# A change to a kernel

A Trainium2 kernel in raw Bass. Each change is traced through the code before it is run; then its result is given, and at the end why.

## The inputs

From the reference program:

~~~python
D_MODEL = 1024
BATCH = 1
SEQ = 256
DEPTH = 4
N_MIXERS = 3
EPS = 1e-6
SB_HEAD_DIM = 64
SB_HEADS = D_MODEL // SB_HEAD_DIM
Q_BLOCK = 128
CHUNK = 128
SG_WIDTH = D_MODEL
SG_GROUPS = 8
SG_HEAD_DIM = SG_WIDTH // SG_GROUPS
SSM_GROUP = 16
SSM_GROUPS = D_MODEL // SSM_GROUP
SSM_STATE = 64
DT_MIN = 1e-3
DT_MAX = 1e-1
D_FF = 2816
CONV_K = 3
N_A = (DEPTH + 2) // 3
N_B = (DEPTH + 1) // 3
N_C = DEPTH // 3
DEPTH_2 = 1
HEAD_DIM = 64
ROPE_DIM = HEAD_DIM // 4
ROPE_THETA = 500000.0
NORM_EPS = 1e-6
ATTN_SCALE = HEAD_DIM ** -0.5
NSA_HEADS = 8
NSA_GROUPS = 2
NSA_REP = NSA_HEADS // NSA_GROUPS
CMP_LEN = 32
CMP_STRIDE = 16
CMP_HIDDEN = 256
SEL_BLOCK = 64
SEL_TOPN = 8
WINDOW = 512
WIN_QBLOCK = 128
NSA_QCHUNK = 64
MOBA_HEADS = 8
MOBA_BLOCK = 256
MOBA_TOPK = 3
MOBA_QCHUNK = 16
PAD_MULT = 256
D_FF_2 = ((-(-8 * D_MODEL // 3)) + 255) // 256 * 256
PLE_DIM = 256
IN_COLS = sum(IN_SPLITS)
IN_CUTS = tuple(int(c) for c in np.cumsum(IN_SPLITS)[:-1])
def setup_inputs(seed=0):
    out = dict(first_inputs(seed))
    for name, value in second_inputs(seed + 1).items():
        if name != "x":
            out[name + "_2"] = value
    return out
def setup_inputs(seed=0):
    import zlib
    import numpy as np
    out = dict(_drawn_inputs(seed))
    spreads = {}
    factors = {'sg_norm_g': 2.926,
     'ssm_lam_re': 8.0,
     'ssm_log_dt': 2.749,
     'ssm_b_re': 3.601,
     'ssm_b_im': 3.583,
     'ssm_c_re': 3.63,
     'ssm_c_im': 3.501,
     'ffn_conv_b': 4.392,
     'nsa_q_gain_2': 6.33,
     'nsa_kc_gain_2': 8.0,
     'nsa_ks_gain_2': 8.0,
     'nsa_kw_gain_2': 8.0,
     'nsa_pe_k_2': 8.0,
     'nsa_pe_v_2': 3.957,
     'moba_q_gain_2': 6.347,
     'moba_k_gain_2': 7.138,
     'g_ple_2': 3.645}
    for name, (base, spread) in spreads.items():
        noise = np.random.default_rng([zlib.crc32(name.encode()), seed]).standard_normal(out[name].shape)
        drawn = base * np.exp(spread * noise) if base else spread * noise
        out[name] = __import__('jax').numpy.asarray(drawn.astype(out[name].dtype))
    for name, factor in factors.items():
        out[name] = (out[name] * factor).astype(out[name].dtype)
    return out
~~~

## The kernel

This version passes the check below. Parts that the changes do not touch are left out, as marked.

~~~python
from contextlib import ExitStack
import numpy as np
import concourse.bass as bass
from concourse import mybir
ALU = mybir.AluOpType
ACT_F = mybir.ActivationFunctionType
AX = mybir.AxisListType
F32 = mybir.dt.float32
F32R = mybir.dt.float32r
I32 = mybir.dt.int32
P = 128
T = 256
# ... lines 13 to 22 left out
SEMAPHORE = {name: of for of, names in {
# ... lines 24 to 31 left out
    "norm_dve": ("part", "scaled", "x_norm", "fn", "fn_sum"),
    "rstd_pool": ("rstd", "fn_rstd", "vg_rstd", "turn_rstd", "kc_rstd", "heads_scaled", "rope_pool", "rope_pool2", "rope_pool3", "rope_moba", "rope_nsa"),
# ... lines 34 to 45 left out
    "resid_dve": ("x_half", "x_new"),
    "ple_dve": ("pg_prod", "x_out"),
    "ple_act": ("pj", "pg_sig"),
# ... lines 49 to 56 left out
class Signals:
    def __init__(self):
        self.handle, self.count, self.value, self.final = {}, {}, {}, False
    def up(self, name, *key, by=1):
        of = SEMAPHORE.get(name, name)
        n = self.count.get(of, 0) + by
        self.count[of] = n
        assert self.value.get((name, key), n if self.final else None) == (n if self.final else None), (name, key)
        self.value[name, key] = n
        return self.handle.get(of), by
    def on(self, name, *key):
        return SEMAPHORE.get(name, name), self.value[name, key] if self.final else 0
# ... lines 69 to 71 left out
    def then_inc(self, sem, by):
        return self
NOP = Nop()
class Eng:
    def __init__(self, e, sig):
        self.e, self.sig, self.seen = e, sig, {}
    def wait_ge(self, name, value):
        if self.e is not None and self.seen.get(name, 0) < value:
            self.seen[name] = value
            self.e.wait_ge(self.sig.handle[name], value)
# ... lines 82 to 85 left out
    def activation(self, *a, **k):
        return NOP if self.e is None else self.e.activation(*a, **k)
# ... lines 88 to 91 left out
    def tensor_scalar(self, *a, **k):
        return NOP if self.e is None else self.e.tensor_scalar(*a, **k)
# ... lines 94 to 125 left out
def weight_plan(A):
# ... lines 127 to 141 left out
        up, dn = (A["ffn_w_up"][l], A["ffn_w_down"][l]) if l < 4 else (A["w_ffn_in_2"][0], A["w_ffn_out_2"][0])
# ... lines 143 to 145 left out
                    tile(("up", l, s, blk), rows(up, 0, 8, s * DFF + blk * 256, s * DFF + (blk + 1) * 256), 8, 256)
# ... lines 147 to 162 left out
    def second():
# ... lines 164 to 176 left out
        for i in range(4):
            tile(("proj", "second", i), rows(A["w_out_2"][0], i * 256, 2, 0, D), 2, D)
    def ple():
        tile(("pp",), rows(A["w_ple_proj_2"][0], 0, 2, 0, D), 2, D)
        for c in range(4):
            tile(("pg", c), rows(A["w_ple_gate_2"][0], 0, 8, c * 256, (c + 1) * 256), 8, 256)
    stick("stick0", 0), ffn(0), gating(), ffn(1), s5(), ffn(2), stick("stick1", 1), ffn(3), second(), ffn(4), ple()
# ... lines 184 to 186 left out
class Net:
    def __init__(self, nc, A, out, stack):
        self.nc, self.A, self.out = nc, A, out
        self.sig = Signals()
        self.up, self.on = self.sig.up, self.sig.on
# ... lines 192 to 197 left out
        self.xh = sb("xh", [P, KT, T], F32R)
        self.xl = sb("xl", [P, KT, T], F32R)
        self.oh = sb("oh", [P, KT, T], F32R)
        self.ol = sb("ol", [P, KT, T], F32R)
# ... lines 202 to 213 left out
        self.B = [stack.enter_context(nc.psum_tensor(f"ps{i}", [P, 512], F32)) for i in range(8)]
# ... lines 215 to 222 left out
    def small(self, name, n):
        if name not in self.smalls:
            self.smalls[name] = self.sm[:, self.sm_used:self.sm_used + n]
            self.sm_used += n
            assert self.sm_used <= 640
        return self.smalls[name]
# ... lines 229 to 242 left out
    def cut_hi(self, ac, key, ahead=NHL - 1):
# ... lines 244 to 259 left out
    def cut_lo(self, dv, key, ahead=NHL - 1):
        last = min(self.index[key] + ahead, len(self.plan) - 1)
        while self.lo_done <= last:
            i = self.lo_done
            _, _, k, n = self.plan[i]
            s = slice(0, k * n)
            if i == 0:
                dv.wait_ge(*self.on("hi_first"))
                dv.tensor_tensor(self.wlo[0][:, 0:1024], self.raw[0][:, 0:1024], self.whi[0][:, 0:1024].bitcast(F32),
                                 ALU.subtract).then_inc(*self.up("lo_first"))
                s = slice(1024, 2048)
            dv.wait_ge(*self.on("hi", i))
            dv.tensor_tensor(self.wlo[i % NHL][:, s], self.raw[i % NRAW][:, s], self.whi[i % NHL][:, s].bitcast(F32),
                             ALU.subtract).then_inc(*self.up("lo", i))
            self.lo_done += 1
# ... lines 275 to 282 left out
    def mm3(self, pe, o, ah, al, bh, bl, first, last):
        pe.matmul(o, ah, bh, start=first, stop=False)
        pe.matmul(o, ah, bl, start=False, stop=False)
        return pe.matmul(o, al, bh, start=False, stop=last)
    def feat_major(self, pe, w, m, nk, o, ah, al, k0=0, ol_of=None):
        for k in range(nk):
            if ol_of is not None:
                pe.wait_ge(*self.on("ol", ol_of, k0 + k))
            ins = self.mm3(pe, o, w[0][:, k, m * P:(m + 1) * P], w[1][:, k, m * P:(m + 1) * P], ah[:, k0 + k, :], al[:, k0 + k, :],
                           k == 0, k == nk - 1)
        return ins
    def feat_major_pair(self, pe, w, bank, st):
        for k in range(KT):
            if st in self.RAW and k == 2:
                self.raw_turn_pe(pe, st, 1, 1)
            pe.wait_ge(*self.on("xl", st, k))
            if st == "stick0" and k == 4:
                pe.wait_ge(*self.on("lo", 0))
            for m in range(2):
                o, c = bank[:, m * 256:(m + 1) * 256], slice(m * P, (m + 1) * P)
                pe.matmul(o, w[0][:, k, c], self.xh[:, k, :], start=k == m == 0, stop=False, skip_group_check=True)
                pe.matmul(o, w[0][:, k, c], self.xl[:, k, :], start=False, stop=False, skip_group_check=True)
                ins = pe.matmul(o, w[1][:, k, c], self.xh[:, k, :], start=False, stop=k == KT - 1, skip_group_check=True)
        return ins
    def tok_major(self, pe, w, nk, k0, nK, ah, al, outs, n, xl_of=None):
        for k in range(nk):
            if xl_of is not None:
                pe.wait_ge(*self.on("xl", xl_of, max(k0 + k, 1)))
            for t in range(2):
                for j in range(len(outs[t])):
                    ts = slice(t * P, (t + 1) * P)
                    ins = self.mm3(pe, outs[t][j], ah[:, k0 + k, ts], al[:, k0 + k, ts], w[0][:, k, j * n:(j + 1) * n],
                                   w[1][:, k, j * n:(j + 1) * n], k0 + k == 0, k0 + k == nK - 1)
        return ins
    def into_residual(self, pe, w, k0, key, st, first, final):
        outs = [[self.B[4 + 2 * t + j][:, :] for j in range(2)] for t in range(2)]
        hi, lo = (self.xh, self.xl) if st == "second" else (self.oh, self.ol)
        def part(k, t, j):
            return self.mm3(pe, outs[t][j], hi[:, k0 + k, t * P:(t + 1) * P], lo[:, k0 + k, t * P:(t + 1) * P],
                            w[0][:, k, j * 512:(j + 1) * 512], w[1][:, k, j * 512:(j + 1) * 512], first and k == 0, final and k == 1)
        if final and st in self.RAW_AFTER:
            nxt = self.RAW_AFTER[st]
            for t, j in ((0, 0), (1, 0), (0, 1), (1, 1)):
                if t == j == 1:
                    pe.wait_ge(*self.on("x_new", nxt, 1, 0))
                    for tt in range(2):
                        self.raw_turn_pe(pe, nxt, tt, 0)
# ... lines 330 to 337 left out
                for j in range(2):
                    part(0, t, j)
                    ins = part(1, t, j)
                    if (t, j) != (1, 1):
                        ins.then_inc(*self.up("sum", st, t, j))
            ins.then_inc(*self.up("tile", *key))
            return
        for k in range(2):
            for t in range(2):
                for j in range(2):
                    ins = part(k, t, j)
        ins.then_inc(*self.up("tile", *key))
    def add_residual(self, dv, st, nxt, key):
        if nxt in self.RAW:
            for t, j in ((0, 0), (1, 0), (0, 1), (1, 1)):
                xs, b = self.x[:, t, j * 512:(j + 1) * 512], self.B[4 + 2 * t + j]
                if t == j == 1:
# ... lines 355 to 360 stand in the diff
            for j in range(2):
                xs, b = self.x[:, t, j * 512:(j + 1) * 512], self.B[4 + 2 * t + j]
                if (t, j) == (1, 1):
                    if nxt != "second":
                        self.sums_dve(dv, nxt, 0)
                    self.diag_dve(dv, nxt, 0)
                    dv.wait_ge(*self.on("tile", *key))
                    dv.tensor_tensor(xs[:, 0:256], b[:, 0:256], xs[:, 0:256], ALU.add).then_inc(*self.up("x_half", nxt))
                    dv.tensor_tensor(xs[:, 256:512], b[:, 256:512], xs[:, 256:512], ALU.add).then_inc(*self.up("x_new", nxt, 1, 1))
                else:
                    dv.wait_ge(*self.on("sum", st, t, j))
                    dv.tensor_tensor(xs, b[:, :], xs, ALU.add).then_inc(*self.up("x_new", nxt, t, j))
                    if nxt == "second" and (t, j) == (0, 1):
                        self.final_sums_dve(dv, 0)
        self.rstd(dv, nxt, 1)
    def rstd(self, dv, st, t):
        if st == "second":
# ... lines 378 to 381 left out
    def out_proj_pe(self, pe, st, i, more=()):
# ... lines 383 to 386 left out
        for k in (i,) if st == "second" else (2 * i, 2 * i + 1):
            pe.wait_ge(*self.on("ol", st, k))
# ... lines 389 to 395 left out
        po.wait_ge(*self.on("const", "nones"))
        po.affine_select(out=self.ntri[:, :], in_=self.nones[:, :], compare_op=ALU.is_ge, fill=0.0, base=0,
                         pattern=[[-1, P]], channel_multiplier=1).then_inc(*self.up("const", "ntri"))
        po.memset(self.hpi[:, :], float(np.pi / 2)).then_inc(*self.up("const", "hpi"))
        po.memset(self.mhalf[:, :], -0.5).then_inc(*self.up("const", "mhalf"))
    def setup_sp(self, sp):
        xin = self.A["x"].rearrange("b (t p) d -> p (b t) d", p=P)
        for j in range(2):
            for t in range(2):
                c = slice(j * 512, (j + 1) * 512)
                sp.dma_start(self.x[:, t, c], xin[:, t, c]).then_inc(*self.up(f"x_in{t}{j}", by=16))
        pst = self.ar[:, 0:P]
        sp.dma_start(pst[0:64, :], self.A["norm_g"].rearrange("a b (k p) -> (a b k) p", p=P)).then_inc(*self.up("gains_in", by=16))
    def gains_pe(self, pe):
        pe.wait_ge(*self.on("gains_in"))
        pe.wait_ge(*self.on("const", "ident"))
        pe.transpose(self.B[0][:, 0:64], self.ar[0:64, 0:P], self.ident[0:64, 0:64]).then_inc(*self.up("gains_turned"))
# ... lines 413 to 422 stand in the diff
            b, c = self.raw_at(st, kt)
            ins = pe.transpose(b[:, c + t * P:c + (t + 1) * P], self.x[:, t, kt * P:(kt + 1) * P], self.ident[:, :])
            if t:
                ins.then_inc(*self.up("x_turned", st, kt))
    def raw_high_act(self, ac, st, j):
        for kt in range(4 * j, 4 * j + 4):
            b, c = self.raw_at(st, kt)
            ac.wait_ge(*self.on("x_turned", st, kt | 1))
            ac.activation(self.xh[:, kt, :], b[:, c:c + 256], ACT_F.Copy, scale=self.gcol(self.RAW[st] + kt)).then_inc(*self.up("xh", st, kt))
    def raw_low_dve(self, dv, st, j):
        for kt in range(4 * j, 4 * j + 4):
            b, c = self.raw_at(st, kt)
            dv.wait_ge(*self.on("xh", st, kt | 1))
            dv.scalar_tensor_tensor(self.xl[:, kt, :], b[:, c:c + 256], self.gcol(self.RAW[st] + kt), self.xh[:, kt, :].bitcast(F32),
                                    ALU.mult, ALU.subtract).then_inc(*self.up("xl", st, kt))
    def raw_act(self, ac, st):
        ss = self.small("ss" + st, 5)
        ac.wait_ge(*self.on("gains2" if self.RAW[st] >= 64 else "gains"))
        def squares(t, j):
            c = slice(j * 512, (j + 1) * 512)
            ac.wait_ge(*self.on("x_new", st, t, j))
            ac.activation(self.jk[:, t, c], self.x[:, t, c], ACT_F.Square, accum_out=ss[:, 2 * t + j:2 * t + j + 1]).then_inc(*self.up("squared", st, t, j))
        self.raw_high_act(ac, st, 0)
        squares(0, 0)
        squares(1, 0)
        squares(0, 1)
        self.raw_high_act(ac, st, 1)
        squares(1, 1)
    def raw_sums_dve(self, dv, st):
        ss, rs = self.small("ss" + st, 5), self.small("rs" + st, 6)
        dv.wait_ge(*self.on("squared", st, 1, 1))
        for t in range(2):
            dv.tensor_scalar(rs[:, 2 + t:3 + t], ss[:, 2 * t:2 * t + 1], ss[:, 2 * t + 1:2 * t + 2], D * EPS, ALU.add, ALU.add).then_inc(*self.up("part", st, t))
    def raw_diag_dve(self, dv, st):
        rs, dg = self.small("rs" + st, 6), self.diag(st)
        for t in range(2):
            dv.wait_ge(*self.on("rstd", st, t))
            dv.tensor_scalar(dg[:, t, :], self.ident[:, :], rs[:, t:t + 1], -32.0, ALU.mult, ALU.mult).then_inc(*self.up("scaled", st, t))
    def raw_scale_pe(self, pe, st):
        for t in range(2):
            pe.wait_ge(*self.on("scaled", st, t))
            ins = pe.matmul(self.B[3][:, t * P:(t + 1) * P], self.nones[:, :], self.diag(st)[:, t, :], start=True, stop=True)
        ins.then_inc(*self.up("r_turned", st))
# ... lines 466 to 472 stand in the diff
        banks = self.norm_banks(st)
        n = KT // len(banks)
        return self.B[banks[kt // n]], (kt % n) * 256
    def bank_read(self, st, b):
        if st == "ffn2":
            return (b % 4) // 2, 1 - b // 4
        return ((b - 4) // 2, b % 2) if b >= 4 else None
    def diag(self, st):
        return carve(self.ar, 2048, 2, P) if st == "second" else carve(self.ar, 8192, 2, P)
    def wait_x(self, e, st, t, j, half=False):
        if st == "stick0":
            e.wait_ge(*self.on(f"x_in{t}{j}"))
        elif half:
            e.wait_ge(*self.on("x_half", st))
        else:
            e.wait_ge(*self.on("x_new", st, t, j))
    def norm_act(self, ac, st, gcol, more=None):
        ss = self.small("ss" + st, 5)
        if st == "s5":
            ac.wait_ge(*self.on("s5_e", 3, 1))
        for t in range(2):
            for j in range(2):
                last = t == j == 1
                c = slice(j * 512, 768 if last else (j + 1) * 512)
                self.wait_x(ac, st, t, j, last)
                ac.activation(self.jk[:, t, c], self.x[:, t, c], ACT_F.Square,
                              accum_out=ss[:, 2 * t + j:2 * t + j + 1]).then_inc(*self.up("squared", st, t, j))
        if st == "second":
            self.wait_x(ac, st, 1, 1)
            ac.activation(self.jk[:, 1, 768:1024], self.x[:, 1, 768:1024], ACT_F.Square, accum_out=ss[:, 4:5]).then_inc(*self.up("squared", st, 1, 2))
        if more:
            more()
        self.turned_act(ac, st, gcol)
    def turned_act(self, ac, st, gcol):
# ... lines 507 to 510 left out
        for kt in range(KT):
            b, c = self.turned_at(st, kt)
            ac.wait_ge(*self.on("x_turned", st, kt // n))
            ac.activation(self.xh[:, kt, :], b[:, c:c + 256], ACT_F.Copy, scale=self.gcol(gcol + kt)).then_inc(*self.up("xh", st, kt))
    def sums_dve(self, dv, st, t):
        ss, rs = self.small("ss" + st, 5), self.small("rs" + st, 6)
        if t == 0:
            dv.wait_ge(*self.on("squared", st, 0, 1))
            dv.tensor_scalar(rs[:, 2:3], ss[:, 0:1], ss[:, 1:2], D * EPS, ALU.add, ALU.add).then_inc(*self.up("part", st, 0))
        else:
            xb = self.x[:, 1, 768:1024]
            dv.wait_ge(*self.on("squared", st, 1, 0))
            dv.tensor_scalar(rs[:, 4:5], ss[:, 2:3], D * EPS, None, ALU.add)
# ... lines 524 to 527 left out
            dv.tensor_scalar(rs[:, 3:4], ss[:, 4:5], ss[:, 3:4], rs[:, 4:5], ALU.add, ALU.add).then_inc(*self.up("part", st, 1))
    def diag_dve(self, dv, st, t):
        rs, dg = self.small("rs" + st, 6), self.diag(st)
        dv.wait_ge(*self.on("rstd", st, t))
        if st == "stick0":
            dv.wait_ge(*self.on("const", "ident"))
        dv.tensor_scalar(dg[:, t, :], self.ident[:, :], rs[:, t:t + 1], 32.0, ALU.mult, ALU.mult).then_inc(*self.up("scaled", st, t))
    def rstd_pool(self, po, st):
        rs = self.small("rs" + st, 6)
        for t in range(2):
# ... lines 538 to 540 left out
            po.tensor_tensor(rs[:, t:t + 1], rs[:, 2 + t:3 + t], self.mhalf[:, 0:1], ALU.pow).then_inc(*self.up("rstd", st, t))
    def turned_dve(self, dv, st, gcol):
        n = KT // len(self.norm_banks(st))
        for kt in range(KT):
            b, c = self.turned_at(st, kt)
            dv.wait_ge(*self.on("xh", st, n * (kt // n) + n - 1))
            dv.scalar_tensor_tensor(self.xl[:, kt, :], b[:, c:c + 256], self.gcol(gcol + kt), self.xh[:, kt, :].bitcast(F32),
                                    ALU.mult, ALU.subtract).then_inc(*self.up("xl", st, kt))
    def norm_pe(self, pe, st):
        banks, dg = self.norm_banks(st), self.diag(st)
        n = KT // len(banks)
        if st == "stick0":
            self.gains_pe(pe)
            pe.wait_ge(*self.on("gains"))
        for t in range(2):
            pe.wait_ge(*self.on("scaled", st, t))
            for kt in range(KT):
                b, c = self.turned_at(st, kt)
                read = self.bank_read(st, banks[kt // n]) if st != "stick0" and t == 0 else None
                if read:
                    pe.wait_ge(*self.on("x_new", st, *read))
                ins = pe.matmul(b[:, c + t * P:c + (t + 1) * P], self.x[:, t, kt * P:(kt + 1) * P], dg[:, t, :], start=True, stop=True)
                if t and kt % n == n - 1:
                    ins.then_inc(*self.up("x_turned", st, kt // n))
# ... lines 565 to 577 left out
    def ffn_pe(self, pe, l, hook=None):
        st = f"ffn{l}"
        raw = st in self.RAW
        for blk in range(NB + 2):
            if blk < NB:
                for s in range(2):
                    w = self.tile(pe, "up", l, s, blk)
# ... lines 585 to 594 left out
                    if raw and blk == s == 0:
                        self.raw_turn_pe(pe, st, 0, 1)
                    if blk == s == 0:
                        ins = self.feat_major_pair(pe, w, self.B[0], st)
                    else:
                        for m in range(2):
                            ins = self.feat_major(pe, w, m, 8, self.up_bank(blk, s)[:, m, :], self.xh, self.xl)
# ... lines 602 to 613 left out
    def ffn_act(self, ac, l, hook=None):
        raw = f"ffn{l}" in self.RAW
        for blk in range(NB + 2):
            if blk < NB:
                self.cut_hi(ac, ("up", l, 0, blk))
            if 1 <= blk <= NB:
# ... lines 620 to 632 left out
                ac.activation(self.oh[:, 2 * i:2 * i + 2, :], self.prod_buf(b), ACT_F.Copy).then_inc(*self.up("oh_ffn", l, b))
# ... lines 634 to 640 left out
            if blk < NB and l < 4:
# ... lines 642 to 645 left out
                for s in range(2):
                    ac.wait_ge(*(self.on("up_scaled", l, blk, s) if raw else self.on("tile", "up", l, s, blk)))
                    up = self.up_scaled()[:, 2 * s:2 * s + 2, :] if raw else self.up_bank(blk, s)
                    for m in range(2):
                        ins = ac.activation(c[:, 2 * s + m, :], up[:, m, :], ACT_F.Identity,
                                            scale=self.conv_col(l, blk, 2, s, m), bias=self.conv_col(l, blk, 3, s, m))
# ... lines 652 to 654 left out
    def ffn_dve(self, dv, l, nxt, hook=None):
        st = f"ffn{l}"
        raw = st in self.RAW
        for blk in range(NB + 2):
            if raw and blk == 0:
                self.cut_lo(dv, ("up", l, 1, 0), 0)
                self.raw_sums_dve(dv, st)
# ... lines 662 to 665 left out
            if 1 <= blk <= NB:
# ... lines 667 to 676 left out
                dv.tensor_tensor(self.ol[:, 2 * i:2 * i + 2, :], p, self.oh[:, 2 * i:2 * i + 2, :].bitcast(F32),
# ... lines 678 to 703 left out
        self.add_residual(dv, st, nxt, ("dn", l, NB - 1))
# ... lines 705 to 711 left out
    def stick_out(self, p):
        return self.B[{5: 4, 6: 0, 7: 2}.get(p, 5)]
# ... lines 714 to 717 left out
    def stick_pe(self, pe, st, early=None):
        qT, kT, v, (m_, _, w_) = self.stick_bufs()
        B = self.B
        def qk(s, c):
# ... lines 722 to 727 left out
            else:
                for m in range(2):
                    ins = self.feat_major(pe, w, m, 8, self.qk_bank(s, c)[:, m * 256:(m + 1) * 256], self.xh, self.xl)
            ins.then_inc(*self.up("tile", "qk", st, s, c))
        def vals(blk, s):
# ... lines 733 to 738 left out
            ins = self.tok_major(pe, w, 4, 4 * s, 8, self.xh, self.xl, [[B[6][:, :]], [B[7][:, :]]], 512)
# ... lines 740 to 760 left out
        def values(p):
# ... lines 762 to 768 left out
            elif 1 <= p < 5:
                pe.wait_ge(*self.on("ol", st, p - 1))
# ... lines 771 to 775 left out
        def fill(what, *key):
            if what == "proj":
                more = [("qk_out", st, 3, 1), ("v_act", st, 1), ("v_dve", st, 1), ("ol", st, 5)]
# ... lines 779 to 784 left out
        for n in range(10):
# ... lines 786 to 792 left out
            for f in self.BEFORE.get(n, ()):
# ... lines 794 to 802 left out
    def stick_act(self, ac, st, early=None):
        qT, kT, v, (_, ln_, w_) = self.stick_bufs()
        B = self.B
        def qk(s, c):
# ... lines 807 to 809 left out
            if c == 0:
                ac.activation(qT[:, 2 * s:2 * s + 2, :], bv, ACT_F.Copy, scale=0.125).then_inc(*self.up("qk_out", st, s, c))
# ... lines 812 to 824 left out
        def high(p):
            ac.wait_ge(*self.on("values", st, p))
            ac.activation(self.oh[:, p, :], self.stick_out(p)[:, 0:256], ACT_F.Copy).then_inc(*self.up("oh", st, p))
        qk(0, 0)
        qk(0, 1)
        for n in range(10):
# ... lines 831 to 840 left out
            for f in self.BEFORE.get(n, ()):
# ... lines 842 to 853 left out
    def stick_dve(self, dv, st, nxt, early=None):
        qT, kT, v, (m_, ln_, _) = self.stick_bufs()
        B = self.B
        def low(p):
            dv.wait_ge(*self.on("oh", st, p))
            dv.tensor_tensor(self.ol[:, p, :], self.stick_out(p)[:, 0:256], self.oh[:, p, :].bitcast(F32), ALU.subtract).then_inc(*self.up("ol", st, p))
# ... lines 860 to 872 left out
        for n in range(10):
            if 2 <= n and n != 6:
                low(n - 2)
            for f in self.BEFORE.get(n, ()):
# ... lines 877 to 896 left out
        self.add_residual(dv, st, nxt, ("proj", st, 3))
    def stick_pool(self, po, st, early=None):
# ... lines 899 to 935 left out
        B, cst = self.B, self.cst
# ... lines 937 to 958 left out
        B = self.B
# ... lines 960 to 982 left out
    def gating_pe(self, pe):
        _, vg, _, _, _ = self.gating_bufs()
        B = self.B
        for blk in range(2):
            for s in range(2):
                w = self.tile(pe, "gv", blk, s)
                ins = self.tok_major(pe, w, 4, 4 * s, 8, self.xh, self.xl, [[B[2 * blk][:, :]], [B[2 * blk + 1][:, :]]], 512,
# ... lines 990 to 999 left out
        for s in range(4):
# ... lines 1001 to 1003 left out
            for m in range(2):
                ins = self.feat_major(pe, w, m, 8, B[4 + s % 3][:, m * 256:(m + 1) * 256], self.xh, self.xl)
# ... lines 1006 to 1013 left out
    def gating_act(self, ac):
        uT, vg, _, jk, gb = self.gating_bufs()
        B, ss = self.B, self.small("ssg", 2)
# ... lines 1017 to 1025 left out
        def high(g):
            ac.wait_ge(*self.on("sg_prod", g))
            ac.activation(self.oh[:, g, :], gb[g % 3], ACT_F.Copy).then_inc(*self.up("oh", "gate", g))
# ... lines 1029 to 1042 left out
    def gating_pool(self, po):
        ss, rs = self.small("ssg", 2), self.small("rsg", 2)
        po.wait_ge(*self.on("vg_mean"))
        po.tensor_tensor(rs, ss, self.mhalf[:, 0:2], ALU.pow).then_inc(*self.up("vg_rstd"))
    def gating_dve(self, dv, nxt):
        uT, vg, bB, jk, gb = self.gating_bufs()
        ss, rs = self.small("ssg", 2), self.small("rsg", 2)
# ... lines 1050 to 1058 left out
        def product(g):
# ... lines 1060 to 1062 left out
            if g >= 3:
                dv.wait_ge(*self.on("ol", "gate", g - 3))
# ... lines 1065 to 1070 left out
            dv.wait_ge(*self.on("oh", "gate", g))
            dv.tensor_tensor(self.ol[:, g, :], gbuf, self.oh[:, g, :].bitcast(F32), ALU.subtract).then_inc(*self.up("ol", "gate", g))
        for s in range(4):
            self.cut_lo(dv, ("gu", s))
            if s == 0:
                dv.wait_ge(*self.on("vg_rstd"))
                dv.tensor_scalar(vg[:, 0, :], vg[:, 0, :], rs[:, 0:1], None, ALU.mult)
                dv.tensor_scalar(vg[:, 1, :], vg[:, 1, :], rs[:, 1:2], None, ALU.mult).then_inc(*self.up("vg_scaled"))
# ... lines 1079 to 1084 left out
        self.add_residual(dv, "gate", nxt, ("proj", "gate", 3))
    def s5_views(self):
# ... lines 1087 to 1090 left out
        pr = self.small("s5p", 192)
# ... lines 1092 to 1112 left out
    def s5_masks(self):
        m = self.small("s5m", 8)
        return m[:, 0:2], m[:, 2:4], m[:, 4:6]
    def s5_params_pool(self, po):
# ... lines 1117 to 1124 left out
        po.iota(self.small("s5i", 4).bitcast(I32)[:, 0:1], [[0, 1]], base=0, channel_multiplier=1).then_inc(*self.up("s5_iota"))
# ... lines 1126 to 1217 left out
    def s5_powers_pool(self, po):
# ... lines 1219 to 1226 left out
        po.tensor_tensor(b["DE"], self.small("s5eye", 32).unsqueeze(1).to_broadcast([P, 8, 32]),
# ... lines 1228 to 1245 left out
    def s5_prep_pe(self, pe, l):
# ... lines 1247 to 1254 left out
        def at1(blk):
# ... lines 1256 to 1258 left out
            for j in self.S5_B.get(blk, ()):
# ... lines 1260 to 1293 left out
    def s5_prep_act(self, ac, l):
        k, b = self.s5_views(), self.s5_prep_bufs()
        def at0(blk):
            if blk == 4:
# ... lines 1298 to 1302 left out
                ac.activation(k["cs"], k["t3"], ACT_F.Sin, scale=-1.0, bias=self.hpi[:, 0:1]).then_inc(*self.up("s5_cos"))
        def at1(blk):
            for j in self.S5_B.get(blk + 1, ()):
# ... lines 1306 to 1425 left out
    def s5_pe(self, pe):
        U4, _, R = self.s5_bufs()
        B = self.B
# ... lines 1429 to 1470 left out
        def glu(hf, c, s):
# ... lines 1472 to 1478 left out
            pe.wait_ge(*self.on("ol", "s5", 2 * s + 1))
# ... lines 1480 to 1503 left out
        for hf in range(2):
            glu(hf, 1, 1)
            if hf:
                pe.wait_ge(*self.on("x_new", "ffn2", 1, 0))
# ... lines 1508 to 1535 left out
    def s5_magnitudes(self, ac, j):
# ... lines 1537 to 1541 left out
        ac.activation(mg[:, :, :, 0], par6[:, 0:1].unsqueeze(2).to_broadcast([P, 4, 2]), ACT_F.Copy, scale=0.0).then_inc(*self.up("s5_mag", j))
# ... lines 1543 to 1560 left out
    def s5_act(self, ac):
        _, yT, R = self.s5_bufs()
        B = self.B
        def gelu(n):
            ac.wait_ge(*self.on("y", 2 * n + 1))
            if n:
                ac.wait_ge(*self.on("ol", "s5", n - 1))
            ac.activation(yT, B[2 + n % 2][:, :].rearrange("p (a b) -> p a b", b=256), ACT_F.Gelu_apprx_tanh).then_inc(*self.up("y_gelu", n))
            ac.wait_ge(*self.on("y_gelu", n))
            ac.activation(self.oh[:, 2 * n:2 * n + 2, :], yT, ACT_F.Copy).then_inc(*self.up("oh", "s5", n))
# ... lines 1571 to 1616 left out
        for hf in range(2):
            self.cut_hi(ac, ("glu", hf, 1, 1))
            self.cut_hi(ac, ("glu", hf, 0, 1))
            for t in range(2):
                g = self.ar[:, 4096 + 512 * (2 * hf + t):4608 + 512 * (2 * hf + t)]
                ac.wait_ge(*(self.on("tile", "glu", hf, 1, 1) if t else self.on("glu_first", hf, 1, 1)))
                ac.activation(g, self.glu_bank(hf, 1, t)[:, :], ACT_F.Sigmoid).then_inc(*self.up("glu_gate", hf, t))
# ... lines 1624 to 1634 left out
    def s5_dve(self, dv, nxt):
        U4, yT, R = self.s5_bufs()
        mag4, B = self.s5_views()["mag4"], self.B
# ... lines 1638 to 1668 left out
        def low(n):
            dv.wait_ge(*self.on("oh", "s5", n))
            dv.tensor_tensor(self.ol[:, 2 * n:2 * n + 2, :], yT, self.oh[:, 2 * n:2 * n + 2, :].bitcast(F32),
                             ALU.subtract).then_inc(*self.up("ol", "s5", n))
# ... lines 1673 to 1705 left out
        for hf in range(2):
            self.cut_lo(dv, ("glu", hf, 1, 1))
            self.cut_lo(dv, ("glu", hf, 0, 1), 2 - hf)
            if hf:
                self.raw_low_dve(dv, nxt, 0)
            for t in range(2):
# ... lines 1712 to 1717 left out
                dv.tensor_tensor(xs, xs, g, ALU.add).then_inc(*self.up("x_new", nxt, t, hf))
        self.raw_low_dve(dv, nxt, 1)
    def nsa_views(self):
# ... lines 1721 to 1726 left out
        for name, n in (("iv", 8), ("an", 24), ("sn", 24), ("cs", 24), ("rt", 24), ("pf", 3)):
            v[name] = self.small(name, n)
        v["pi"] = self.small("pi", 3).bitcast(I32)
        return v
    def nsa_prep_pool(self, po):
# ... lines 1732 to 1734 left out
        po.wait_ge(*self.on("x_new", "ffn3", 1, 1))
# ... lines 1736 to 1785 left out
    def nsa_prep_act(self, ac):
        v = self.nsa_views()
        def at(blk):
            if blk == 8:
# ... lines 1790 to 1793 left out
                ac.activation(v["cs"], v["rt"], ACT_F.Sin, scale=-1.0, bias=self.hpi[:, 0:1]).then_inc(*self.up("nsa_cos"))
# ... lines 1795 to 1829 left out
    def final_rstd_pool(self, po):
        rs = self.small("rsf", 4)
        po.wait_ge(*self.on("fn", 1))
        po.tensor_tensor(rs[:, 2:4], rs[:, 0:2], self.mhalf[:, 0:2], ALU.pow).then_inc(*self.up("fn_rstd"))
    def final_sums_dve(self, dv, t):
        st, v = "second", self.nsa_views()
        s2, rs = self.small("sf2", 5), self.small("rs" + st, 6)
# ... lines 1837 to 1839 left out
        for o, lo, hi, j in parts:
# ... lines 1841 to 1843 left out
            if o == 2:
                dv.wait_ge(*self.on("fn_sum", 2))
                dv.tensor_scalar(rs[:, 4:5], s2[:, 2:3], D * EPS * EPS, None, ALU.add).then_inc(*self.up("part", st, 1, 0))
        if t == 0:
            dv.wait_ge(*self.on("fn_sum", 1))
            dv.tensor_scalar(rs[:, 2:3], s2[:, 0:1], s2[:, 1:2], D * EPS * EPS, ALU.add, ALU.add).then_inc(*self.up("part", st, 0))
        else:
            dv.wait_ge(*self.on("fn_sum", 4))
            dv.wait_ge(*self.on("part", st, 1, 0))
            dv.tensor_scalar(rs[:, 3:4], s2[:, 4:5], s2[:, 3:4], rs[:, 4:5], ALU.add, ALU.add).then_inc(*self.up("part", st, 1))
# ... lines 1854 to 1856 left out
    def final_norm_dve(self, dv):
        v, s1, rs = self.nsa_views(), self.small("sssecond", 5), self.small("rsf", 4)
        dv.tensor_scalar(rs[:, 0:1], s1[:, 0:1], s1[:, 1:2], D * EPS, ALU.add, ALU.add)
        dv.tensor_scalar(rs[:, 1:2], s1[:, 2:3], s1[:, 3:4], D * EPS, ALU.add, ALU.add).then_inc(*self.up("fn", 0))
        dv.wait_ge(*self.on("fn", 0))
        dv.tensor_tensor(rs[:, 1:2], rs[:, 1:2], s1[:, 4:5], ALU.add).then_inc(*self.up("fn", 1))
        self.turned_dve(dv, "second", 104)
        dv.wait_ge(*self.on("fn_rstd"))
        dv.tensor_scalar(rs[:, 2:4], rs[:, 2:4], 32.0, None, ALU.mult).then_inc(*self.up("fn", 2))
    def x_norm_dve(self, dv):
        v, rs = self.nsa_views(), self.small("rsf", 4)
        dv.wait_ge(*self.on("fn", 2))
        dv.wait_ge(*self.on("x_turned", "second", 7))
        for t in range(2):
            for c in (0, 512):
                xs = self.x[:, t, c:c + 512]
                ins = dv.scalar_tensor_tensor(xs, xs, rs[:, 2 + t:3 + t], v["FG"][:, c:c + 512], ALU.mult, ALU.mult)
# ... lines 1874 to 1882 left out
    def mix_views(self):
        a, a2 = self.ar, self.ar2
        v = {"QK": carve(a, 0, 2, 28, 64), "VV": carve(a, 3584, 2, 12, 64), "GT": carve(a, 5120, 2, 24),
             "SQ": [carve(a, 5184 + 512 * i, 8, 64) for i in range(3)], "RSQ": carve(a, 6720, 2, 28), "RSC": carve(a, 6784, 4, 256), "RSN": carve(a2, 4608, 4, 192),
             "QT": carve(a2, 0, 14, 256), "KT2": carve(a2, 3584, 2, 2, 256), "kcv": carve(a, 9216, 2, 256),
             "fh": self.oh[:, :, :].rearrange("p a b -> p (a b)"), "fl": self.ol[:, :, :].rearrange("p a b -> p (a b)"),
# ... lines 1889 to 1894 left out
        st = self.small("cmp_st", 48)
        v["mx"], v["sums"], v["rcp"] = st[:, 0:16], st[:, 16:32], st[:, 32:48]
        v["sv"] = [self.small(f"sv{i}", 6) for i in range(6)]
        return v
    def second_pe(self, pe):
        N, V, B = self.nsa_views(), self.mix_views(), self.B
        QK, QT, VV = V["QK"], V["QT"], V["VV"]
        def block(name):
            bk = self.BLOCK_BANKS[name]
            for s in range(2):
# ... lines 1905 to 1910 left out
                self.tok_major(pe, w, 4, 4 * s, 8, self.xh, self.xl, [[B[bk[t]][:, :]] for t in range(2)], 512).then_inc(*self.up("tile", name, s))
        w = self.tile(pe, "kc")
        self.feat_major_pair(pe, w, B[0], "second").then_inc(*self.up("tile", "kc"))
# ... lines 1914 to 1931 left out
        for k in range(KT):
            ins = self.mm3(pe, B[2][0:24, 0:256], w[0][:, k, :], w[1][:, k, :], self.xh[:, k, :], self.xl[:, k, :], k == 0, k == KT - 1)
# ... lines 1934 to 1939 left out
        for i in range(4):
            self.out_proj_pe(pe, "second", i, [("gate_mul", 1, 1)])
# ... lines 1942 to 1954 left out
    def merge_pe(self, pe, w, i, s):
        b = self.B[self.MERGE_BANK[i, s]]
        for n, k in enumerate((0, 1, 2, 3) if i % 2 == 0 else (0, 2, 1, 3)):
            pe.wait_ge(*self.on("ol", "y", 2 + k // 2 if i % 2 == 0 else k % 2))
            kk = 4 + k if i % 2 == 0 else k
            for m in range(2):
                o, c = b[:, m * 256:(m + 1) * 256], slice((2 * s + m) * P, (2 * s + m + 1) * P)
                pe.matmul(o, w[0][:, k, c], self.oh[:, kk, :], start=n == m == 0, stop=False, skip_group_check=True)
                pe.matmul(o, w[0][:, k, c], self.ol[:, kk, :], start=False, stop=False, skip_group_check=True)
                ins = pe.matmul(o, w[1][:, k, c], self.oh[:, kk, :], start=False, stop=n == 3, skip_group_check=True)
        ins.then_inc(*(self.up("tile", "mup", i) if s else self.up("mup_half", i)))
    def y_turn_pe(self, pe, V, p):
        src, bank = V["OA"].rearrange("p t h d -> p t (h d)"), self.B[self.Y_TURN[p][1]]
        for k, kt in enumerate(range(KT)[self.y_tiles(p)]):
            for t in range(2):
                ins = pe.transpose(bank[:, k * 256 + t * P:k * 256 + (t + 1) * P], src[:, t, kt * P:(kt + 1) * P], self.ident[:, :])
        ins.then_inc(*self.up("y_turned", p))
    def y_turn_act(self, ac, p):
        ac.wait_ge(*self.on("y_turned", p))
        ac.activation(self.oh[:, self.y_tiles(p), :], self.B[self.Y_TURN[p][1]][:, :].rearrange("p (a b) -> p a b", b=256),
                      ACT_F.Copy).then_inc(*self.up("oh", "y", p))
    def y_turn_dve(self, dv, p):
        dv.wait_ge(*self.on("oh", "y", p))
        dv.tensor_tensor(self.ol[:, self.y_tiles(p), :], self.B[self.Y_TURN[p][1]][:, :].rearrange("p (a b) -> p a b", b=256),
                         self.oh[:, self.y_tiles(p), :].bitcast(F32), ALU.subtract).then_inc(*self.up("ol", "y", p))
# ... lines 1980 to 1982 left out
    def attend_pe(self, pe, N, V):
        B, QT, VV, side = self.B, V["QT"], V["VV"], self.B[7]
# ... lines 1985 to 2053 left out
        def c_values(t):
            pe.wait_ge(*(self.on("cmp_out", 0) if t else self.on("ol", "y", 3)))
            pe.matmul(side[:, :], V["PC"][:, t, :], N["BD"].rearrange("p a b -> p (a b)"), start=True,
                      stop=True).then_inc(*self.up("c_out", t))
        def compress(c, i):
            w = self.tile(pe, "cmp", c, i)
            pe.wait_ge(*self.on("qt_act", 6))
            for l in range(8):
                o = (c * 16 + 8 * i + l) * 30
                ins = self.mm3(pe, side[0:30, 256 * c:256 * c + 256], V["fh"][:, o:o + 30], V["fl"][:, o:o + 30], w[0][:, l, :], w[1][:, l, :],
                               i == 0 and l == 0, i == 1 and l == 7)
            ins.then_inc(*self.up("tile", "cmp", c, i))
        def gate(i, m):
# ... lines 2067 to 2069 left out
            ins = self.feat_major(pe, self.w_gate, m, 8, B[6][:, m * 256:(m + 1) * 256], self.xh, self.xl)
# ... lines 2071 to 2078 left out
        for n in range(28):
# ... lines 2080 to 2118 left out
            if n in self.Y_SIDE:
                p = self.Y_SIDE[n]
                pe.wait_ge(*self.on("a_norm", {2: 3, 3: 7, 0: 19}[p]))
                pe.wait_ge(*{2: self.on("c_pc"), 3: self.on("ol", "y", 2), 0: self.on("cmp_out", 1)}[p])
# ... lines 2123 to 2125 left out
        pe.wait_ge(*self.on("ol", "y", 0))
# ... lines 2127 to 2129 left out
    def second_act(self, ac):
        N, V, B = self.nsa_views(), self.mix_views(), self.B
# ... lines 2132 to 2177 left out
        ac.activation(V["GTF"], B[2][0:24, 0:256], ACT_F.Sigmoid).then_inc(*self.up("mix_sig"))
        self.attend_act(ac, N, V)
        for i in (1, 3):
            self.cut_hi(ac, ("mup", 3) if i == 1 else ("proj", "second", 0))
            for s2 in (i - 1, i):
                ac.wait_ge(*self.on("gate_sum", s2))
                ac.activation(self.xh[:, 2 * s2:2 * s2 + 2, :], V["GZ"][0][s2], ACT_F.Copy).then_inc(*self.up("oh", "second", s2))
        for i in range(1, 4):
            self.cut_hi(ac, ("proj", "second", i))
# ... lines 2187 to 2190 left out
    def attend_act(self, ac, N, V):
        side = self.B[7]
        def gate_sig(br, s):
            gz = V["GZ"][br][s]
            ac.wait_ge(*self.on("gz_out", 4 * br + s))
            ac.activation(gz, gz, ACT_F.Sigmoid).then_inc(*self.up("gz_sig", br, s))
        for n in range(28):
# ... lines 2198 to 2210 left out
            if n < 24:
                p_, sv = V["PB"][n % 3], V["sv"][n % 6]
                ac.wait_ge(*self.on("a_nmax", n))
                for i, (lo, hi) in enumerate(((0, P), (P, 384))):
                    ins = ac.activation(p_[:, lo:hi], p_[:, lo:hi], ACT_F.Exp, scale=SCALE, bias=sv[:, i:i + 1], accum_out=sv[:, 2 + i:3 + i])
# ... lines 2216 to 2223 left out
            if n == self.C_SCORES + 1:
                ac.wait_ge(*self.on("sc_top"))
                ac.activation(V["sc16"], V["sc16"], ACT_F.Exp, scale=SCALE).then_inc(*self.up("sc_exp"))
# ... lines 2227 to 2285 left out
    def second_dve(self, dv, nxt):
        N, V, B = self.nsa_views(), self.mix_views(), self.B
# ... lines 2288 to 2355 left out
        for i in (1, 3):
# ... lines 2357 to 2362 left out
            if i == 3:
                self.cut_lo(dv, ("proj", "second", 0))
            for s2 in (i - 1, i):
                dv.wait_ge(*self.on("oh", "second", s2))
                dv.tensor_tensor(self.xl[:, 2 * s2:2 * s2 + 2, :], V["GZ"][0][s2], self.xh[:, 2 * s2:2 * s2 + 2, :].bitcast(F32),
                                 ALU.subtract).then_inc(*self.up("ol", "second", s2))
        for i in range(1, 4):
            self.cut_lo(dv, ("proj", "second", i), 2 if i < 3 else 1)
        self.add_residual(dv, "second", nxt, ("proj", "second", 3))
# ... lines 2372 to 2382 left out
    def attend_dve(self, dv, N, V):
        B, side, OA = self.B, self.B[7], V["OA"]
# ... lines 2385 to 2392 left out
        for n in range(29):
# ... lines 2394 to 2407 left out
            if self.TURN.get(n - 1) in (0, 2):
# ... lines 2409 to 2516 left out
                        ins = pe.transpose(b[:, kk * 256 + t * P:kk * 256 + (t + 1) * P], ps[:, t, kk * P:(kk + 1) * P], self.ident[:, :])
                ins.then_inc(*self.up("p_turned"))
        return at
    def p_turn_act(self, ac):
        def at(blk):
            if blk == 2:
                ac.wait_ge(*self.on("p_turned"))
                ac.activation(self.oh[:, 6:8, :], self.B[2][:, :].rearrange("p (a b) -> p a b", b=256), ACT_F.Copy).then_inc(*self.up("oh", "p"))
        return at
    def p_turn_dve(self, dv):
        def at(blk):
            if blk == 2:
                dv.wait_ge(*self.on("oh", "p"))
                dv.tensor_tensor(self.ol[:, 6:8, :], self.B[2][:, :].rearrange("p (a b) -> p a b", b=256), self.oh[:, 6:8, :].bitcast(F32),
                                 ALU.subtract).then_inc(*self.up("prep_out", 4, 2))
        return at
    def ple_pe(self, pe):
# ... lines 2534 to 2568 stand in the diff
            cc = slice(c * 256, (c + 1) * 256)
            for t in range(2):
                dv.wait_ge(*self.on("pg_sig", c, t))
                dv.tensor_tensor(sg[:, t, cc], sg[:, t, cc], pj[:, t, cc], ALU.mult).then_inc(*self.up("pg_prod", c, t))
                dv.wait_ge(*self.on("pg_prod", c, t))
                dv.tensor_tensor(self.x[:, t, cc], self.x[:, t, cc], sg[:, t, cc], ALU.add).then_inc(*self.up("x_out", c, t))
    def stores(self, sp):
        dst = self.out.rearrange("b (t p) d -> p (b t) d", p=P)
        for c in range(4):
            cc = slice(c * 256, (c + 1) * 256)
            for t in range(2):
                sp.wait_ge(*self.on("x_out", c, t))
                sp.dma_start(dst[:, t, cc], self.x[:, t, cc]).then_inc(*self.up("stored", c, t, by=16))
        sp.wait_ge(*self.on("stored", 3, 1))
    def sync(self, sp):
        self.setup_sp(sp)
        self.loads(sp)
        self.stores(sp)
    def gpsimd(self, po):
# ... lines 2588 to 2598 left out
        self.rstd_pool(po, "ffn2")
        self.rstd_pool(po, "stick1")
        self.stick_pool(po, "stick1")
        self.rstd_pool(po, "ffn3")
        self.nsa_prep_pool(po)
        self.rstd_pool(po, "second")
        self.final_rstd_pool(po)
        self.second_pool(po)
        self.rstd_pool(po, "ffn4")
        self.rstd_pool(po, "ple")
    def scalar(self, ac):
        self.hi_done = 0
        ac.preload_act_table_set("natural_log_exp_and_others")
        self.norm_act(ac, "stick0", 0, more=lambda: self.cut_hi(ac, ("qk", "stick0", 0, 0), 0))
        self.stick_act(ac, "stick0")
        self.norm_act(ac, "ffn0", 8)
        self.ffn_act(ac, 0, self.s5_prep_act(ac, 0))
        self.norm_act(ac, "gate", 16)
        self.gating_act(ac)
        self.norm_act(ac, "ffn1", 24)
        self.ffn_act(ac, 1, self.s5_prep_act(ac, 1))
        self.norm_act(ac, "s5", 32)
        self.s5_act(ac)
        self.raw_act(ac, "ffn2")
        self.ffn_act(ac, 2)
        ac.preload_act_table_set("natural_log_exp_and_others")
        self.norm_act(ac, "stick1", 48)
        self.stick_act(ac, "stick1")
        self.raw_act(ac, "ffn3")
        self.ffn_act(ac, 3, self.nsa_prep_act(ac))
        self.norm_act(ac, "second", 104, more=lambda: ac.wait_ge(*self.on("nsa_rot")))
        self.second_act(ac)
        self.raw_act(ac, "ffn4")
        self.ffn_act(ac, 4, self.p_turn_act(ac))
        self.ple_act(ac)
    def vector(self, dv):
        self.lo_done = 0
        self.rstd(dv, "stick0", 0)
        self.gains_dve(dv)
        self.rstd(dv, "stick0", 1)
        self.cut_lo(dv, ("qk", "stick0", 0, 0), 0)
        self.turned_dve(dv, "stick0", 0)
        self.stick_dve(dv, "stick0", "ffn0", self.early_dve(dv))
        self.turned_dve(dv, "ffn0", 8)
        self.ffn_dve(dv, 0, "gate", self.s5_prep_dve(dv, 0))
        self.turned_dve(dv, "gate", 16)
        self.gating_dve(dv, "ffn1")
        self.turned_dve(dv, "ffn1", 24)
        self.ffn_dve(dv, 1, "s5", self.s5_prep_dve(dv, 1))
        self.turned_dve(dv, "s5", 32)
        self.s5_dve(dv, "ffn2")
        self.ffn_dve(dv, 2, "stick1")
        self.turned_dve(dv, "stick1", 48)
        self.stick_dve(dv, "stick1", "ffn3")
        self.ffn_dve(dv, 3, "second", self.nsa_prep_dve(dv))
        self.final_norm_dve(dv)
        self.second_dve(dv, "ffn4")
        self.ffn_dve(dv, 4, "ple", self.p_turn_dve(dv))
        self.ple_dve(dv)
    def tensor(self, pe):
        self.tiles_used = 0
        self.norm_pe(pe, "stick0")
        self.stick_pe(pe, "stick0", self.early_pe(pe))
        self.norm_pe(pe, "ffn0")
        self.ffn_pe(pe, 0, self.s5_prep_pe(pe, 0))
        self.norm_pe(pe, "gate")
        self.gating_pe(pe)
        self.norm_pe(pe, "ffn1")
        self.ffn_pe(pe, 1, self.s5_prep_pe(pe, 1))
        self.norm_pe(pe, "s5")
        self.s5_pe(pe)
        self.ffn_pe(pe, 2)
        self.norm_pe(pe, "stick1")
        self.stick_pe(pe, "stick1")
        self.ffn_pe(pe, 3, self.nsa_prep_pe(pe))
        self.norm_pe(pe, "second")
# ... lines 2675 to 2713 left out
~~~

## The check

Each version is built for the chip and then run in the instruction-level simulator with its race detector on. The run must end, and the outputs must be finite and agree with the reference within bounds. A version can fail by a data race, a semaphore race, a deadlock, NaN or inf, wrong values, a read of memory that it has not written, or a refusal by the build. The simulator fills memory that was never written with NaN and refuses most reads of bytes that still belong to an earlier tile. The race detector takes semaphore waits and drains, with what follows from them, as order. Queue order serves between TensorE's matmuls and transposes, except in the row-tile case below; on another engine it does not order a compute instruction's write after an earlier compute instruction's read, whatever the distance. It also counts as data races, when nothing orders them, two engines on one PSUM bank and 32-partition quadrant, reads included; two matmuls from different row tiles of one tiling mode into one bank and quadrant; and two Pool instructions in which different Q7 cores both read or both write the same 16 partitions, the cores being counted from each operand's start partition. A wait on an engine's compute instruction covers its earlier compute instructions. Most reads of SBUF or PSUM bytes last written under another tensor's name are refused, padding included.

## Change 1, to the kernel above

~~~diff
--- before.py
+++ after.py
@@ -355,6 +355,8 @@
                     self.raw_low_dve(dv, nxt, 0)
                 dv.wait_ge(*(self.on("tile", *key) if t == j == 1 else self.on("sum", st, t, j)))
                 dv.tensor_tensor(xs, b[:, :], xs, ALU.add).then_inc(*self.up("x_new", nxt, t, j))
+            if nxt == "ple":
+                self.cut_lo(dv, ("pp",), 1)
             self.raw_low_dve(dv, nxt, 1)
             return
         for t in range(2):
@@ -413,10 +415,11 @@
     def gains_dve(self, dv):
         dv.wait_ge(*self.on("gains_turned"))
         dv.tensor_copy(self.gt[:, 0:64], self.B[0][:, 0:64]).then_inc(*self.up("gains"))
-    RAW = {"ffn2": 40, "ffn3": 56, "ffn4": 72}
-    RAW_AFTER = {"stick1": "ffn3", "second": "ffn4"}
+    RAW = {"ffn2": 40, "ffn3": 56, "ffn4": 72, "ple": 80}
+    RAW_AFTER = {"stick1": "ffn3", "second": "ffn4", "ffn4": "ple"}
+    RAW_BANKS = {"ffn2": (4, 5, 6, 7), "ple": (4, 6, 5, 7)}
     def raw_at(self, st, kt):
-        return self.B[((4, 5, 6, 7) if st == "ffn2" else (4, 6, 5, 3))[kt // 2]], kt % 2 * 256
+        return self.B[self.RAW_BANKS.get(st, (4, 6, 5, 3))[kt // 2]], kt % 2 * 256
     def raw_turn_pe(self, pe, st, t, j):
         pe.wait_ge(*self.on("x_new", st, t, j))
         for kt in range(4 * j, 4 * j + 4):
@@ -466,7 +469,7 @@
     def raw_scale(self):
         return self.ar[:, 5120:5376]
     NORM_BANKS = {"stick0": (4, 5, 0, 1, 2, 3, 6, 7), "stick1": (4, 5, 0, 1, 2, 3, 6, 7), "s5": (4, 5, 0, 1, 2, 3, 6, 7),
-                  "ffn2": (0, 1, 4, 5, 6, 7, 2, 3), "ple": (4, 5, 6, 7)}
+                  "ffn2": (0, 1, 4, 5, 6, 7, 2, 3), }
     def norm_banks(self, st):
         return self.NORM_BANKS.get(st, (0, 1, 2, 3, 4, 5, 6, 7))
     def turned_at(self, st, kt):
@@ -2534,35 +2537,49 @@
         B = self.B
         w = self.tile(pe, "pp")
         outs = [[B[2 * t + j][:, :] for j in range(2)] for t in range(2)]
-        self.tok_major(pe, w, 2, 0, 2, self.oh[:, 6:8, :], self.ol[:, 6:8, :], outs, 512).then_inc(*self.up("tile", "pp"))
-        self.norm_pe(pe, "ple")
+        for k in range(2):
+            if k:
+                pe.wait_ge(*self.on("x_new", "ple", 1, 1))
+                self.raw_turn_pe(pe, "ple", 0, 1)
+                self.raw_turn_pe(pe, "ple", 1, 1)
+            ins = self.tok_major(pe, [h[:, k:k + 1, :] for h in w], 1, k, 2, self.oh[:, 6:8, :], self.ol[:, 6:8, :], outs, 512)
+        ins.then_inc(*self.up("tile", "pp"))
         for c in range(4):
             w = self.tile(pe, "pg", c)
             for t in range(2):
+                if t:
+                    pe.wait_ge(*self.on("pj", c // 2, c % 2))
                 for k in range(8):
                     pe.wait_ge(*self.on("xl", "ple", max(k, 1)))
-                    ins = self.mm3(pe, B[4 + c][:, t * 256:(t + 1) * 256], self.xh[:, k, t * P:(t + 1) * P], self.xl[:, k, t * P:(t + 1) * P],
+                    ins = self.mm3(pe, B[4 - 4 * t + c][:, 0:256], self.xh[:, k, t * P:(t + 1) * P], self.xl[:, k, t * P:(t + 1) * P],
                                    w[0][:, k, :], w[1][:, k, :], k == 0, k == 7)
+                if t == 0:
+                    ins.then_inc(*self.up("pg_half", c))
             ins.then_inc(*self.up("tile", "pg", c))
     def ple_act(self, ac):
         pj, sg = self.ple_bufs()
         B = self.B
+        self.raw_act(ac, "ple")
         self.cut_hi(ac, ("pp",))
-        self.norm_act(ac, "ple", 80)
         ac.wait_ge(*self.on("tile", "pp"))
         for t in range(2):
             for j in range(2):
                 ac.activation(pj[:, t, j * 512:(j + 1) * 512], B[2 * t + j][:, :], ACT_F.Copy).then_inc(*self.up("pj", t, j))
         for c in range(4):
             self.cut_hi(ac, ("pg", c))
-            ac.wait_ge(*self.on("tile", "pg", c))
             for t in range(2):
-                ac.activation(sg[:, t, c * 256:(c + 1) * 256], B[4 + c][:, t * 256:(t + 1) * 256], ACT_F.Sigmoid).then_inc(*self.up("pg_sig", c, t))
+                ac.wait_ge(*self.on("pg_half", c) if t == 0 else self.on("tile", "pg", c))
+                ac.wait_ge(*self.on("scaled", "ple", t))
+                ac.activation(sg[:, t, c * 256:(c + 1) * 256], B[4 - 4 * t + c][:, 0:256], ACT_F.Sigmoid,
+                              scale=self.small("rsple", 6)[:, 4 + t:5 + t]).then_inc(*self.up("pg_sig", c, t))
     def ple_dve(self, dv):
         pj, sg = self.ple_bufs()
-        self.cut_lo(dv, ("pp",), 1)
-        self.turned_dve(dv, "ple", 80)
+        rs = self.small("rsple", 6)
+        self.raw_sums_dve(dv, "ple")
         self.cut_lo(dv, ("pp",))
+        for t in range(2):
+            dv.wait_ge(*self.on("rstd", "ple", t))
+            dv.tensor_scalar(rs[:, 4 + t:5 + t], rs[:, t:t + 1], 32.0, None, ALU.mult).then_inc(*self.up("scaled", "ple", t))
         dv.wait_ge(*self.on("pj", 1, 1))
         for c in range(4):
             self.cut_lo(dv, ("pg", c))
~~~

### Trace

1. Hunks in order.
 - `add_residual`: for `nxt == "ple"`, a `cut_lo(("pp",), 1)` between the last add and `raw_low_dve(…, 1)`.
 - Tables: "ple" joins `RAW` (gain column 80), `RAW_AFTER["ffn4"]` is "ple", `RAW_BANKS["ple"]` is (4, 6, 5, 7). "ple" leaves `NORM_BANKS`.
 - `ple_pe`: the pp product is split by k over banks 0-3, with raw transposes between. The gate goes to bank 4+c for t=0 and bank c for t=1. New semaphore `pg_half`, new wait on `pj`.
 - `ple_act`: `raw_act` replaces `norm_act` and precedes `cut_hi(("pp",))`. Sigmoid takes a [P, 1] scale from `rsple` columns 4, 5.
 - `ple_dve`: `raw_sums_dve`, and 32·rstd into `rsple` 4, 5 under "scaled".

2. Do the first raw transposes overwrite unread sums? `into_residual` for ffn4 takes (0,0), (1,0), (0,1), (1,1) into banks 4, 6, 5, 7. Before (1,1) it waits `x_new` (ple,1,0) and transposes kt 0..3 into banks 4 and 6. DVE adds in the same order, so this wait covers the reads of both banks. kt 4..7 go to banks 5 and 7, behind `pe.wait_ge(*self.on("x_new", "ple", 1, 1))`, which covers the reads of 5 and 7. DVE's read of bank 5 and PE's writes to 4 and 6 touch different banks. No conflict.

3. Readers of the raw banks. ACT reads kt 4 only after `x_turned` 5, so bank 5 is complete. DVE reads kt 4 only after `xh` 5, so ACT has left bank 5 and is at most in bank 7. kt 0..3 behave alike with banks 4 and 6, while PE sums into bank 7. The pair rule `kt | 1` matches two tiles a bank, as the Trainium skill's PSUM page demands: engines kept apart by bank and quadrant.

4. Is `xh` or `xl` overwritten while ffn4 still uses it? `xh` kt 0 is written after `x_turned` (ple,1). That signal sits on a PE instruction after all of ffn4's up matmuls, and a wait covers the earlier ones. `xl` follows through `xh`. Closed.

5. pp product. At k=0, `tok_major(…, 1, 0, 2, …)` has start true and stop false; at k=1, `k0 + k == 1` gives stop. Weights are `h[:, k:k+1, :]` indexed 0, and activations are index k0+k of `oh[:, 6:8]`. The transposes between land in banks 5 and 7, so the has_written bits of banks 0-3 are untouched. `tile pp` is signalled after k=1.

6. Gate, t=0. c=0 writes bank 4 at k=0 after `xl` 1. DVE has then read kt 0 and 1 of bank 4, and ACT before it. By k=7 all eight `xl` are in, so c=1..3 may take banks 5, 6, 7. t=1: `pj` (c//2, c%2) is the copy out of bank 2t+j = c. For c=0 that is (0,0) and bank 0; for c=2, (1,0) and bank 2; for c=3, (1,1) and bank 3. Each bank is written after its own copy, and no gate bank is reused. Sigmoid waits `pg_half` or `tile pg` before reading.

7. Value of the scale. `rs[2+t]` is sum of squares + D·EPS; Pool's pow by -0.5 gives rstd; times 32 = sqrt(1024) gives the norm factor. Output partitions of the gate are the tokens of block t, so a [P, 1] scale per t is the right axis, and the gain is already in `xh` and `xl`. ScalarE takes a per-partition pointer scale. `ss` needs only columns 0..3 in the raw form. `rs` columns 4, 5 are written by DVE before ACT reads them, behind `scaled`. The `rsple` width 6 is unchanged.

8. Pool still runs `rstd_pool(po, "ple")`, which reads `rs[2+t]` and writes `rs[t]`. DVE supplies `part` in `raw_sums_dve` and waits `rstd` before multiplying. Lines 538 to 540, where Pool waits, are left out, but the raw stage ffn4 uses the same method.

9. Can the waits form a cycle? DVE's `raw_low_dve(…, 0)` needs ACT's first raw half, which needs PE's turns after `x_new` (1,0), already signalled. Next DVE adds (1,1), signals, and calls `cut_lo(("pp",), 1)`, which cuts up to `lo(pg 0)`. PE needs `hi(pp)` and `lo(pp)` for `self.tile(pe, "pp")`, and then turns kt 4..7. ACT sits in `raw_high_act(…, 1)` until those turns. If `hi(pg 0)` is not cut yet, DVE waits for it only after `lo(pp)`, so PE can go on, ACT finishes `raw_act` and cuts it. That arm is free.

10. The other arm: `cut_hi(("pp",))` now comes after `raw_act`. Should `hi(pp)` not be cut inside `ffn_act(4)`, ACT would wait for turns behind a tile that waits for ACT, a cycle. `cut_hi` looks ahead NHL−1 tiles. `ffn_act` must already reach ("dn", 4, 10), since PE needs it before any ple signal, and pp is the plan's next tile. A cut naming dn 10 reaches pp for NHL of 2 or more. The lines with that call (652 to 654) and NHL's value are left out. The stick1 to ffn3 handover has the same shape: `raw_act` before `cut_hi(("up", 3, 0, 0))`, with PE's tile wait ahead of its last turns, so it rests on look-ahead too. Nothing printed shows a cycle.

11. Tail of the ring. `ple_dve` cuts ahead of pp after ACT's `cut_hi(("pp",))`, which needs nothing from DVE's `scaled`. ACT then copies `pj`; PE t=1 of c=0 waits `pj` (0,0), which depends on `tile pp` alone. ACT's wait for `scaled` needs `squared`, already issued. For c=1, ACT has waited `tile pg 0`, so its slot is free. No cycle.

12. Removed ordering. `norm_pe` waited `scaled` before its transposes, and that chain led back to ACT's squares. `pj` writes now wait `tile pp`, which follows DVE's `x_new` (1,1) and so covers DVE's earlier readers. Placement of `pj` and `sg` is left out. DVE's last write of `x` waits `pg_sig`, which covers ACT's squares and, through `tile pg`, PE's transposes.

13. `pg_half` is raised by PE only, in c order, and `scaled` by DVE only, so no wait can be met by another engine's increment.

14. Weighing: banks, scale and flags agree. The riskiest new access is the t=1 gate write into bank c, closed by `pe.wait_ge(*self.on("pj", c // 2, c % 2))`. The residual doubt is the look-ahead of step 10, whose deciding lines are unseen. The forecast is a pass.

Verdict before the run: it passes the check (chance of passing: 79 in 100).

### Result

The version passed the check. It also gave the right result on a Trainium2 chip.

## Why change 1 passed

A near version failed with a data race:

~~~text
PsumBankConflict: PSUM bank conflict (core 0): Activation READ(ps4) and the earlier PE WRITE(ps4) both use PSUM bank 4, partitions 0-31, and nothing orders them: the earlier instruction is PE instruction #11307 and engine Activation is only synchronized with PE instructions through #11283.
Prior Instruction I-18597 :  PE Matmult out=[dt.float32@ps4_set+256:[[512, 128], [1, 256]]] in=[dt.float32r@whi2_set+1792:[[2048, 128], [1, 256]], dt.float32r@xl_set+1920:[[2048, 128], [1, 128]]] start_tensor_calc=False stop_tensor_calc=True tile_size=(128, 128) tile_position=(0, 0)  update:S[tile]++1
[cut]
~~~

From that version to this one:

~~~diff
--- before.py
+++ after.py
@@ -2548,7 +2548,9 @@
             w = self.tile(pe, "pg", c)
             for t in range(2):
+                if t:
+                    pe.wait_ge(*self.on("pj", c // 2, c % 2))
                 for k in range(8):
                     pe.wait_ge(*self.on("xl", "ple", max(k, 1)))
-                    ins = self.mm3(pe, B[4 + c][:, t * 256:(t + 1) * 256], self.xh[:, k, t * P:(t + 1) * P], self.xl[:, k, t * P:(t + 1) * P],
+                    ins = self.mm3(pe, B[4 - 4 * t + c][:, 0:256], self.xh[:, k, t * P:(t + 1) * P], self.xl[:, k, t * P:(t + 1) * P],
                                    w[0][:, k, :], w[1][:, k, :], k == 0, k == 7)
                 if t == 0:
@@ -2569,5 +2571,5 @@
                 ac.wait_ge(*self.on("pg_half", c) if t == 0 else self.on("tile", "pg", c))
                 ac.wait_ge(*self.on("scaled", "ple", t))
-                ac.activation(sg[:, t, c * 256:(c + 1) * 256], B[4 + c][:, t * 256:(t + 1) * 256], ACT_F.Sigmoid,
+                ac.activation(sg[:, t, c * 256:(c + 1) * 256], B[4 - 4 * t + c][:, 0:256], ACT_F.Sigmoid,
                               scale=self.small("rsple", 6)[:, 4 + t:5 + t]).then_inc(*self.up("pg_sig", c, t))
     def ple_dve(self, dv):
~~~

The easiest place to break is the new `pg_half` overlap. ACT may start the t=0 Sigmoid of a gate block while PE is still summing t=1. The checker's rule, stated with the check and borne out by the message, counts two engines on one PSUM bank and 32-partition quadrant as a race, reads included and whatever the columns.

The near version put both halves in `B[4 + c]`, columns `t * 256` onward. Its message shows this. The PE write is `ps4_set+256`, and `whi2_set+1792` and `xl_set+1920` decode to k=7, t=1, c=0. ACT was synchronized through #11283 and the write is #11307. The gap of 24 is one half's 8 × 3 matmuls, so ACT's likely wait was `pg_half` 0.

`B[4 - 4 * t + c][:, 0:256]` gives t=0 bank 4+c and t=1 bank c. ACT then reads 4+c while PE writes c, and reads c only after `tile pg`, when PE has moved to other banks.

Banks 0 to 3 still hold the pp product, so `pe.wait_ge(*self.on("pj", c // 2, c % 2))` holds each t=1 write until ACT has copied bank c out.

The trace in hindsight. The forecast was right. Step 6 decided it: it works out bank 4+c for t=0, bank c for t=1, "no gate bank is reused", and the `pj` copy that frees bank c. It does not say that the separate banks are what makes the early `pg_half` read safe, and step 14 names only the `pj` wait.



Steps 8, 10 and 12 rest partly on left-out lines: Pool's wait, the `cut_hi` call in `ffn_act` with NHL, and the placement of `pj` and `sg`. The pass settles these doubts for the simulated run; in particular the cycle feared in step 10 did not occur. The name `whi2_set` also implies NHL of at least 3.

To carry over. When a reader is released after half of a PSUM result, check that the half still being written lies in another bank or 32-partition quadrant, since disjoint columns of one bank and quadrant still conflict, and that the new bank's earlier contents have been read out under a wait.
